# A change to a kernel

A Trainium2 kernel in raw Bass. Each change is traced through the code before it is run; then its result is given, and at the end why.

## The inputs

From the reference program:

~~~python
D_MODEL = 2048
BATCH = 1
SEQ = 256
DEPTH = 1
N_MIXERS = 3
HEAD_DIM = 64
N_HEADS = D_MODEL // HEAD_DIM
BRANCH = N_HEADS * HEAD_DIM
N_KV_A = N_HEADS // 8
KV_A = N_KV_A * HEAD_DIM
WINDOW = 128
BLOCK = 128
NORM_EPS = 1e-6
NEG = -1e30
A_COLS = BRANCH + 2 * KV_A + BRANCH
B_COLS = 4 * BRANCH
C_COLS = 4 * BRANCH + N_HEADS
HEAD_DIM_2 = 128
MOBA_HEADS = 8
MOBA_BLOCK = 256
MOBA_TOPK = 3
DSA_HEADS = 8
IDX_HEADS = 16
IDX_DIM = 64
DSA_TOPK_MAX = 256
D_FF = 4 * D_MODEL
ROPE_THETA = 10000.0
Q_CHUNK = 32
RMS_EPS = 1e-6
MOBA_W = MOBA_HEADS * HEAD_DIM_2
DSA_W = DSA_HEADS * HEAD_DIM_2
IN_SIZES = (3 * MOBA_W, 3 * DSA_W, IDX_HEADS * IDX_DIM, IDX_DIM, IDX_HEADS, D_MODEL, D_MODEL)
D_IN = 3 * MOBA_W + 3 * DSA_W + IDX_HEADS * IDX_DIM + IDX_DIM + IDX_HEADS + 2 * D_MODEL
_drawn_inputs = setup_inputs
def setup_inputs(seed=0):
    out = dict(first_inputs(seed))
    for name, value in second_inputs(seed + 1).items():
        if name != "x":
            out[name + "_2"] = value
    return out
def setup_inputs(seed=0):
    import zlib
    import numpy as np
    out = dict(_drawn_inputs(seed))
    spreads = {}
    factors = {'g_post': 2.715,
     'g_pre_mix_2': 2.948,
     'g_post_mix_2': 65.128,
     'g_pre_ffn_2': 69.134,
     'g_post_ffn_2': 120.921}
    for name, (base, spread) in spreads.items():
        noise = np.random.default_rng([zlib.crc32(name.encode()), seed]).standard_normal(out[name].shape)
        drawn = base * np.exp(spread * noise) if base else spread * noise
        out[name] = __import__('jax').numpy.asarray(drawn.astype(out[name].dtype))
    for name, factor in factors.items():
        out[name] = (out[name] * factor).astype(out[name].dtype)
    return out
~~~

## The kernel

This version passes the check below. Parts that the changes do not touch are left out, as marked.

~~~python
from contextlib import ExitStack
import numpy as np
import concourse.bass as bass
from concourse import mybir
F32 = mybir.dt.float32
F32R = mybir.dt.float32r
ALU = mybir.AluOpType
ACT = mybir.ActivationFunctionType
AX = mybir.AxisListType
P = 128
D = 2048
SEQ = 256
T = SEQ // P
KT = D // P
CH = 512
KG = 2
UNIT = KG * CH
SLOTS = 4
UPT = KT // KG
AHEAD = 3
EPS = 1e-6
# ... lines 22 to 29 left out
MASK_W = P + SEQ
# ... lines 31 to 39 left out
KI_COLS = IDX_DIM + IDX_HEADS
COL_GA = COL_KI + KI_COLS
COL_GB = COL_GA + D
SCALE_A = DH_A ** -0.5
# ... lines 44 to 50 left out
TURN_KV, TURN_Q, TURN_ZQ, TURN_Z_LAST, TURN_OUT = 0, 1, 2, 8, 9
TURN_QI, TURN_KI, TURN_QI_2, TURN_GRP, TURN_GATE, TURN_YAB, TURN_YAB_LAST = 13, 14, 15, 16, 28, 30, 39
TURN_WO, TURN_FF1, TURN_FF2, TURNS = 40, 44, 60, 76
CHUNK_GATE, CHUNK_YAB, CHUNK_WO, CHUNK_FF1 = 28, 30, 44, 48
CHUNKS = D // CH
STEPS = (2, 3, 4, 5, 6, 7, 8, 9, 10, 11)
SLOT_SUMS, SLOT_GATE, SLOT_TURN = 10, 12, 14
# ... lines 58 to 67 stand in the diff
C_DIST = C_ONE + P
C_CAUSAL = C_DIST + MASK_W
# ... lines 70 to 74 left out
CONSTS = C_SINI + T * IDX_DIM // 2
V_PRE, V_MIX, V_FFN, V_C = 0, KT, 2 * KT, 3 * KT
VECS = 4 * KT
SH1, SC1, GT1, SH2, SC2, GT2 = range(6)
# ... lines 79 to 90 left out
    for half, c_cos, c_sin in ((DH_2 // 2, C_COS, C_SIN), (IDX_DIM // 2, C_COSI, C_SINI)):
# ... lines 92 to 98 left out
def two_block_kernel(nc, x_in, x_t_in, w_in_a, w_out_a, w_ada, w_in_2, w_moba, w_dsa, w_o, w_ff1, w_ff2,
                     b_ada, g_post, g_post_mix, g_post_ffn, sinks, vecs_in, consts_in, out):
    ctx = ExitStack()
    with ctx:
        def sb(name, shape, dt=F32, on=ctx):
            return on.enter_context(nc.sbuf_tensor(name, shape, dt))
        def sem(name):
            return ctx.enter_context(nc.semaphore(name))
        sb("pad_operands", [P, PAD_OPERANDS])
        raw = sb("raw", [P, SLOTS, UNIT])
        w_hi = sb("w_hi", [P, SLOTS, UNIT], F32R)
        w_lo = sb("w_lo", [P, SLOTS, UNIT], F32R)
        x = sb("x", [P, T, D])
        h_hi = sb("h_hi", [P, KT, SEQ], F32R)
        h_lo = sb("h_lo", [P, KT, SEQ], F32R)
        post_gain = sb("post_gain", [P, D])
        acc_a = sb("acc_a", [P, D])
        acc_b = sb("acc_b", [P, D])
        ada_raw = sb("ada_raw", [P, 2, D // 2])
        consts = sb("consts", [P, CONSTS])
        vecs = sb("vecs", [P, VECS])
        cond = sb("cond", [P, KT])
        pre_gain = sb("pre_gain", [P, KT])
        pre_shift = sb("pre_shift", [P, KT])
        y_sq = sb("y_sq", [P, T, D // CH])
        y_var = sb("y_var", [P, T])
        y_rstd = sb("y_rstd", [P, T])
# ... lines 126 to 128 left out
        root_one = sb("root_one", [P, 1])
        ones_r = sb("ones_r", [P, P], F32R)
# ... lines 131 to 134 left out
        with ExitStack() as a:
# ... lines 136 to 144 left out
            s1 = sb("s1", [P, 2, MASK_W], on=a)
# ... lines 146 to 199 left out
        ones = consts[:, C_ONE:C_ONE + P]
        banks = [ctx.enter_context(nc.psum_tensor(f"bank{n}", [P, CH], F32)) for n in range(8)]
        PAIR_A, PAIR_B = 0, 1
# ... lines 203 to 206 left out
        raw_loaded = [sem(f"raw_loaded{s}") for s in range(SLOTS)]
        hi_ready = sem("hi_ready")
        lo_ready = sem("lo_ready")
        mm_done = sem("mm_done")
# ... lines 211 to 218 stand in the diff
        first_lo = sem("first_lo")
        zeros_ready = sem("zeros_ready")
        ident_loaded = sem("ident_loaded")
        consts_loaded = sem("consts_loaded")
# ... lines 223 to 229 left out
        cond_sig = sem("cond_sig")
        cond_ready = sem("cond_ready")
        ones_ready = sem("ones_ready")
# ... lines 233 to 238 left out
        y_squared = sem("y_squared")
        y_last = sem("y_last")
        y_scaled = sem("y_scaled")
        y_stat = sem("y_stat")
        y_root = sem("y_root")
        x_new = sem("x_new")
        x_squared = sem("x_squared")
        x_stat = sem("x_stat")
# ... lines 247 to 261 left out
        sink_scaled = sem("sink_scaled")
# ... lines 263 to 313 left out
        stored = sem("stored")
        H_NORM0, H_OUT, H_NORM1, H_WO, H_NORM2 = range(0, 5 * UPT, UPT)
# ... lines 316 to 322 stand in the diff
        TILE_FROM = UPT - SLOTS
        MOD_IN_TURN = 3
        MOD_IN_GAPS = (range(3, 15), range(15, 24), range(24, 2 * KT))
# ... lines 326 to 329 left out
        def gate_quarter(q):
            return acc_a[:, q * CH:(q + 1) * CH]
        X_STATS = (0, 3, 7)
        LAST_BANKS = [(t, half * KG + c) for t in range(T) for half in range(2) for c in range(KG)]
        w_a = w_in_a.rearrange("(k p) n -> p k n", p=P)
# ... lines 335 to 346 left out
        def unit_of(turn, s):
            return turn * UPT + s
# ... lines 349 to 354 left out
        def _(sp):
            def load(turn, s, src, first=False):
                if not first:
                    sp.wait_ge(lo_ready, unit_of(turn, s) - SLOTS + 1)
                dst = two(raw[:, s % SLOTS, :], src.shape[1])[:, :, 0:src.shape[2]]
                sp.dma_start(dst, src).then_inc(raw_loaded[s % SLOTS], 16)
# ... lines 361 to 363 left out
            def load_pair(turn, col):
                for s in range(UPT):
                    w, k = (w_m, s) if s < UPT // 2 else (w_d, s - UPT // 2)
                    load(turn, s, w[:, KG * k:KG * k + KG, bass.ds(col, CH)])
            x_tiles = x_in.rearrange("(t p) n -> p t n", p=P)
            def load_x(c):
                sp.dma_start(x[:, :, c * CH:(c + 1) * CH], x_tiles[:, :, c * CH:(c + 1) * CH])\
                    .then_inc(x_loaded[c], 16)
            x_cols = x_t_in.rearrange("p (k n) -> p k n", n=SEQ)
            def load_xt(n, k, tiles):
                sp.dma_start(x_t[:, k:k + tiles, :], x_cols[:, k:k + tiles, :]).then_inc(xt_loaded[n], 16)
# ... lines 375 to 392 stand in the diff
            load_chunk(TURN_Z_LAST, w_a, 2 * D + 2 * KV_COLS - CH)
            with sp.Fori(0, CHUNKS) as i:
                load_chunk(i + TURN_OUT, w_oa, i * CH)
            load_chunk(TURN_QI, w_2, COL_QI)
            for s in range(2 * UPT):
                k = KG * (s // 2)
                col, cols = (COL_QI + CH, CH) if s % 2 else (COL_KI, KI_COLS)
                load(TURN_KI, s, w_2[:, k:k + KG, col:col + cols])
            for half in range(2):
                with sp.Fori(0, 2) as b:
# ... lines 403 to 420 left out
            for t in range(T):
                for c in range(CHUNKS):
                    sp.wait_ge(x_new, (2 * T + t) * CHUNKS + c + 1)
                    sp.dma_start(out_tiles[:, t, c * CH:(c + 1) * CH], x[:, t, c * CH:(c + 1) * CH]).then_inc(stored, 16)
            sp.wait_ge(stored, 16 * T * CHUNKS)
        @block.gpsimd
        def _(pool):
            def clear_acc(acc):
                pool.memset(acc[:, :], 0.0).then_inc(acc_zero, 1)
            def start_acc(acc, part, n):
                pool.wait_ge(acc_zero, n + 1)
                pool.dma_start(acc[0:1, :], b_ada[:, part * D:(part + 1) * D]).then_inc(acc_init[n], 16)
# ... lines 433 to 435 left out
            def load_ada(m, slot, part, k, half, slots=2, first=False):
                if not first:
                    pool.wait_ge(ada_done, m - slots + 1)
                col = part * D + half * (D // 2)
                pool.dma_start(two(ada_slot(slot), 1), w_ad[:, bass.ds(k, 1), col:col + D // 2])\
# ... lines 441 to 443 left out
                    load_ada(m + n, n % 2, part, k + n // 2, n % 2)
            def load_first(m, n, part, k):
# ... lines 446 to 454 stand in the diff
                for n in units:
                    load_group(i, n + ADA_AHEAD)
# ... lines 457 to 460 left out
                pool.tensor_tensor(sum_lo[:, :], part, sum_hi[:, n % 2, :].bitcast(F32), ALU.subtract)\
                    .then_inc(sum_lo_ready, 1)
# ... lines 463 to 474 stand in the diff
                load_group(0, n)
            with pool.Fori(0, CHUNKS - 1) as i:
                load_ahead(i, range(12))
# ... lines 478 to 483 stand in the diff
            init_acc(acc_a, GT1, 2)
            init_acc(acc_b, SH2, 3)
# ... lines 486 to 508 left out
        def _(act):
            def split(turn, s, first=False):
                turn, s = turn + s // UPT, s % UPT
                act.wait_ge(raw_loaded[s % SLOTS], (turn * (UPT // SLOTS) + s // SLOTS + 1) * 16)
                if not first:
                    act.wait_ge(mm_done, unit_of(turn, s) - SLOTS + 1)
                act.activation(used(w_hi, turn, s), used(raw, turn, s), ACT.Copy).then_inc(hi_ready, 1)
# ... lines 516 to 520 left out
            def first_squares(t, c):
                act.wait_ge(x_loaded[c], 16)
                act.activation(y1[:, t, c * CH:(c + 1) * CH], x[:, t, c * CH:(c + 1) * CH], ACT.Square,
                               accum_out=x_sq_part[:, t, c:c + 1]).then_inc(x_squared, 1)
            def norm_root(r):
                act.wait_ge(x_stat, X_STATS[r] + 2)
                act.activation(x_rstd[:, :], x_sq[:, :], ACT.Sqrt).then_inc(x_root, 1)
            def norm_row(r):
                act.wait_ge(rstd_spread, r)
                act.activation(rstd_row[:, :], pair[PAIR_B][0][:, 0:SEQ], ACT.Copy).then_inc(rstd_row_ready, 1)
            def norm_hi(r, s):
# ... lines 532 to 535 left out
                for kk in range(KG):
                    k = KG * s + kk
                    act.wait_ge(n_scaled, KT * (r - 1) + k + 1)
                    act.activation(h_hi[:, k, :], norm_tmp[:, s % 2, kk * SEQ:(kk + 1) * SEQ], ACT.Identity,
                                   bias=pre_shift[:, k:k + 1]).then_inc(n_rounded, 1)
# ... lines 541 to 546 left out
                    if s + 2 < UPT:
                        norm_hi(r, s + 2)
            def first_hi_of(k):
# ... lines 550 to 556 stand in the diff
                for s in range(FIRST_BY_K):
# ... lines 558 to 579 stand in the diff
                    act.wait_ge(sum_rows, n - 1)
                act.activation(sum_hi[:, n % 2, :], part, ACT.Copy).then_inc(sum_hi_ready, 1)
            def round_gate(n, q):
                round_sum(SUMS_GATE[n] + q, gate_quarter(q), GATE_UNITS[n])
            def y_roots(r, t):
                act.wait_ge(y_stat, 2 * ((r - 1) * T + t) + 2)
                act.activation(y_rstd[:, t:t + 1], y_var[:, t:t + 1], ACT.Sqrt).then_inc(y_root, 1)
            def residual_turn(r, turn, p, chunk, n, scratch, y):
                for s in range(TILE_FROM + 1):
# ... lines 589 to 598 left out
            def round_h(src, s):
                act.activation(h_hi[:, KG * s:KG * s + KG, :], src[:, KG * s:KG * s + KG, :], ACT.Copy)\
                    .then_inc(h_hi_ready, 1)
            def chunk_result(t, turn, chunk):
                if t == 0:
                    act.wait_ge(front_done, chunk + 1)
                else:
                    act.wait_ge(mm_done, unit_of(turn, UPT))
            def square_y(p, t, turn, chunk, n, col, scratch):
                chunk_result(t, turn, chunk)
                act.wait_ge(y_squared, n)
# ... lines 610 to 628 stand in the diff
                               kv[:, 0:KV_COLS].rearrange("p (h d) -> p h d", h=KV_A).unsqueeze(2)
                               .to_broadcast([P, KV_A, 2, DH_A]), ACT.Copy, scale=x_rstd[:, t:t + 1]).then_inc(kv_tok, 1)
                act.activation(v1[:, t, :], kv[:, KV_COLS:2 * KV_COLS], ACT.Copy, scale=x_rstd[:, t:t + 1])\
                    .then_inc(evicted[PAIR_A][t], 1)
            def keep_q1(turn):
                for t in range(T):
                    chunk_result(t, turn, turn)
                    act.activation(q1_tok[:, t, :], pair[PAIR_B][t][:, :], ACT.Copy, scale=x_rstd[:, t:t + 1])\
                        .then_inc(evicted[PAIR_B][t], 1)
            def turn_q1(i):
# ... lines 639 to 644 left out
                act.activation(k1_cur[:, :], k1_t[:, bass.ds(i, 1), :], ACT.Copy).then_inc(kv_cur_ready, 1)
                act.activation(v1_cur[:, :, :], v1[:, :, bass.ds(i * DH_A, DH_A)], ACT.Copy).then_inc(kv_cur_ready, 1)
            def attn1_out(i, b):
                act.wait_ge(o1_ready, i * 2 + b + 1)
                act.activation(o_t[:, 2 * b:2 * b + 2, :], two(banks[OUTS][:, :]), ACT.Copy).then_inc(o1_kept, 1)
            def bias(i, j):
# ... lines 651 to 653 left out
                act.activation(bias1[:, j % 2, :], dist8, ACT.Copy, scale=slope_cur[:, j:j + 1]).then_inc(bias_ready, 1)
            def attn1(i, k):
                if k + 1 < GROUP_A:
                    bias(i, k + 1)
                if k < GROUP_A:
# ... lines 659 to 661 left out
                    act.activation(s1[:, k % 2, P:MASK_W], s1[:, k % 2, P:MASK_W], ACT.Exp, bias=neg_cur[:, k, 1:2],
                                   scale=SCALE_A, accum_out=l_cur[:, k, 1:2]).then_inc(p1_ready, 1)
# ... lines 664 to 669 left out
            def sink_share(i):
                act.wait_ge(l1_step, i * 3 + 1)
                act.activation(sink_e[:, :, :], sink_e[:, :, :], ACT.Exp).then_inc(sink_exp, 1)
# ... lines 673 to 678 left out
            def attn1_slot(i, n, steps, sums, gate):
                if n == 0:
                    bias(i, 0)
# ... lines 682 to 688 left out
                    z_sigmoid(i, i * 2 + TURN_ZQ)
                if n == gate:
# ... lines 691 to 701 stand in the diff
                    split(i * 2 + TURN_ZQ, s + AHEAD)
                    attn1_slot(i, s, STEPS, SLOT_SUMS, SLOT_GATE)
# ... lines 704 to 744 left out
            for s in range(2 * UPT):
# ... lines 746 to 748 left out
                if s == 2 * UPT - 2:
                    act.wait_ge(mm_done, unit_of(TURN_KI, s) + 1)
# ... lines 751 to 759 left out
            def attn2(g, k):
                if 1 <= k <= 4:
                    act.wait_ge(p2_turned, g * 4 + k)
                    act.activation(p2_t[:, :], banks[TURNED][:, 0:MASK_W], ACT.Copy).then_inc(p2_t_ready, 1)
                if k < 4:
# ... lines 765 to 767 left out
                    act.activation(s2[:, k % 2, P:MASK_W], s2[:, k % 2, P:MASK_W], ACT.Exp, bias=m2[:, k % 2, 1:2],
                                   scale=SCALE_2, accum_out=l2[:, k % 2, 1:2]).then_inc(p2_ready, 1)
# ... lines 770 to 773 left out
            def group_rest(g):
# ... lines 775 to 782 left out
                for t in range(T):
                    chunk_result(t, g * 3 + TURN_GRP + 2, g * 3 + TURN_GRP + 2)
                    act.activation(v2[:, t, :], pair[PAIR_B][t][:, :], ACT.Copy).then_inc(evicted[PAIR_B][t], 1)
# ... lines 786 to 903 left out
                for b in range(2):
                    ff2_turn(it * 2 + b, b)
# ... lines 906 to 917 stand in the diff
                turn, s = turn + s // UPT, s % UPT
                dve.wait_ge(hi_ready, unit_of(turn, s) + 1)
                dve.tensor_tensor(used(w_lo, turn, s), used(raw, turn, s), used(w_hi, turn, s).bitcast(F32),
                                  ALU.subtract).then_inc(lo_ready, 1)
            def add_ada(m, slot, acc, k, half, loads):
# ... lines 923 to 925 left out
                part = acc[:, half * (D // 2):(half + 1) * (D // 2)]
                dve.scalar_tensor_tensor(part, ada_slot(slot), cond[:, bass.ds(k, 1)], part, ALU.mult, ALU.add)\
# ... lines 928 to 930 left out
            def ada_first(m, n, acc, k):
                add_ada(m + n, n % 4, acc, k, n % 2, (m + n - n % 4) * 4 + 16)
            def y_stats(r, t, squares):
                n = 2 * ((r - 1) * T + t)
                dve.wait_ge(y_squared, squares)
                dve.tensor_reduce(y_var[:, t:t + 1], y_sq[:, t, :], AX.X, ALU.add).then_inc(y_stat, 1)
                dve.wait_ge(y_stat, n + 1)
                dve.tensor_scalar(y_var[:, t:t + 1], y_var[:, t:t + 1], 1.0 / D, EPS, ALU.mult, ALU.add)\
                    .then_inc(y_stat, 1)
            def add_residual(r, t, y):
                n = 2 * ((r - 1) * T + t)
                dve.wait_ge(y_root, n + 1)
                dve.reciprocal(y_rstd[:, t:t + 1], y_rstd[:, t:t + 1]).then_inc(y_root, 1)
                dve.wait_ge(y_root, n + 2)
                for c in range(CHUNKS):
                    piece = x[:, t, c * CH:(c + 1) * CH]
                    dve.scalar_tensor_tensor(piece, y[:, t, c * CH:(c + 1) * CH], y_rstd[:, t:t + 1], piece,
                                             ALU.mult, ALU.add).then_inc(x_new, 1)
# ... lines 949 to 964 left out
            def norm_stats(r):
                dve.wait_ge(x_squared, T * CHUNKS * (r + 1))
                dve.tensor_reduce(x_sq[:, :], x_sq_part[:, :, :], AX.X, ALU.add).then_inc(x_stat, 1)
                dve.wait_ge(x_stat, X_STATS[r] + 1)
                dve.tensor_scalar(x_sq[:, :], x_sq[:, :], 1.0 / D, EPS, ALU.mult, ALU.add).then_inc(x_stat, 1)
                dve.wait_ge(x_root, r + 1)
                dve.reciprocal(x_rstd[:, :], x_rstd[:, :]).then_inc(x_stat, 1)
                if r == 0:
                    return
                dve.wait_ge(x_stat, X_STATS[r] + 3)
                for t in range(T):
                    ins = dve.tensor_scalar(rstd_diag[:, t, :], ident, x_rstd[:, t:t + 1], None, ALU.mult)
                ins.then_inc(x_stat, 1)
            def norm_scale(r, s, gain):
# ... lines 979 to 983 left out
                for kk in range(KG):
# ... lines 985 to 987 left out
                    dve.scalar_tensor_tensor(norm_tmp[:, s % 2, cols], src, gain[:, k:k + 1], rstd_row[:, :],
                                             ALU.mult, ALU.mult).then_inc(n_scaled, 1)
            def norm_lo(r, s):
                for kk in range(KG):
                    k = KG * s + kk
                    dve.wait_ge(n_rounded, KT * r + k + 1)
                    src = norm_tmp[:, s % 2, kk * SEQ:(kk + 1) * SEQ]
                    ins = dve.scalar_tensor_tensor(h_lo[:, k, :], src, pre_shift[:, k:k + 1],
                                                   h_hi[:, k, :].bitcast(F32), ALU.add, ALU.subtract)
                ins.then_inc(h_lo_ready, 1)
            def first_lo_of(k):
                dve.wait_ge(n_rounded, k + 1)
                return dve.scalar_tensor_tensor(h_lo[:, k, :], x_t[:, k, :], vecs[:, V_PRE + k:V_PRE + k + 1],
                                                h_hi[:, k, :].bitcast(F32), ALU.mult, ALU.subtract)
            def first_turn(turn):
                for s in range(FIRST_BY_K):
# ... lines 1004 to 1009 stand in the diff
                for s in range(FIRST_BY_K, UPT + AHEAD):
                    if s < UPT:
# ... lines 1012 to 1029 left out
            def low_h(src, s, done):
                dve.wait_ge(h_hi_ready, done + s + 1)
                dve.tensor_tensor(h_lo[:, KG * s:KG * s + KG, :], src[:, KG * s:KG * s + KG, :],
                                  h_hi[:, KG * s:KG * s + KG, :].bitcast(F32), ALU.subtract).then_inc(h_lo_ready, 1)
            def read_mod(r):
# ... lines 1035 to 1037 left out
                dve.scalar_tensor_tensor(pre_gain[:, :], mod_bank(r)[:, 0:KT], 1.0, vecs[:, gain:gain + KT], ALU.add,
                                         ALU.mult).then_inc(mod_ready, 1)
                dve.wait_ge(mod_ready, 2 * r - 1)
            def read_rest(r):
                dve.wait_ge(mod_columns, 2 * r)
                dve.tensor_copy(pre_shift[:, MOD_READ:KT], rest_bank[:, KT + MOD_READ:2 * KT]).then_inc(mod_ready, 1)
                dve.wait_ge(mod_ready, 2 * r)
            def gate_gain(n, q, bank):
# ... lines 1046 to 1048 left out
                dve.tensor_tensor(part, banks[bank][:, :], part, ALU.mult).then_inc(gain_ready, 1)
            def chunk_result(t, turn, chunk):
                if t == 0:
                    dve.wait_ge(front_done, chunk + 1)
                else:
                    dve.wait_ge(mm_done, unit_of(turn, UPT))
            def scale_y(p, t, n, col, y):
                dve.wait_ge(y_squared, n)
                dve.tensor_tensor(y[:, t, col * CH:(col + 1) * CH], pair[p][t][:, :],
                                  post_gain[:, col * CH:(col + 1) * CH], ALU.mult).then_inc(evicted[p][t], 1)
            dve.sem_inc(s1_masked, 2)
            dve.sem_inc(o1_kept, 1)
            dve.sem_inc(y_tok_ready, T)
# ... lines 1062 to 1078 stand in the diff
                dve.tensor_copy(sink_cur[:, :], sink_sc[:, bass.ds(i * GROUP_A, GROUP_A)]).then_inc(heads_cur, 1)
            def attn1_scores(i, j):
# ... lines 1081 to 1087 left out
                for t, (c0, c1) in enumerate(((0, P), (P, MASK_W))):
                    ins = dve.tensor_tensor_reduce(s1[:, j % 2, c0:c1], banks[SCORES + j % 2][:, c0:c1],
# ... lines 1090 to 1100 left out
            def gate_z(i):
                for t in range(T):
                    dve.wait_ge(z_sig, i * T + t + 1)
                    dve.scalar_tensor_tensor(z_silu[:, t, :], pair[PAIR_A][t][:, :], x_rstd[:, t:t + 1], z_silu[:, t, :],
                                             ALU.mult, ALU.mult).then_inc(evicted[PAIR_A][t], 1)
            def gate_o(i):
                dve.wait_ge(sink_exp, i + 1)
                dve.tensor_tensor(l_cur[:, :, :], l_cur[:, :, :], sink_e[:, :, :], ALU.add).then_inc(l1_step, 1)
# ... lines 1109 to 1112 left out
                for t in range(T):
# ... lines 1114 to 1116 left out
                    dve.tensor_tensor(part, part, inv, ALU.mult).then_inc(o_gated, 1)
            def gate_turned(i):
                dve.wait_ge(o1_kept, i * 2 + 3)
                for t in range(T):
                    tokens = slice(t * P, (t + 1) * P)
                    dve.wait_ge(og_turned, i * T + T + t + 1)
                    dve.tensor_tensor(o_gated_t[:, bass.ds(i * 4, 4), tokens], two(banks[TURNED + t][:, :], 4),
                                      o_t[:, :, tokens], ALU.mult).then_inc(og_ready, 1)
            def attn1_slot(i, n, steps, sums, gate, turn):
# ... lines 1126 to 1128 left out
                split(turn, n % UPT + AHEAD)
                if n == sums:
# ... lines 1131 to 1159 stand in the diff
                        attn1_slot(last, UPT + s, STEPS_LAST, SUMS_LAST, GATE_LAST, TURN_OUT)
                    else:
                        split(TURN_OUT + n, s + AHEAD)
                    if n == 0:
                        if UPT + s == TURN_LAST:
                            gate_turned(last)
                            for k in (6, 7):
# ... lines 1167 to 1173 stand in the diff
                    scale_y((n + 1) % 2, t, n * T + t + 2, n, y1)
            residual_turn(1, TURN_QI - 1, PAIR_A, (7, 6), y1)
            def rope(src, dst, stepped, use, t, n, heads, half, cos0, sin0, copies=1):
                cols = heads * 2 * half
                cos = consts[:, cos0 + t * half:cos0 + (t + 1) * half]
                sin = consts[:, sin0 + t * half:sin0 + (t + 1) * half]
# ... lines 1180 to 1335 left out
            def gate_y(c):
# ... lines 1337 to 1341 left out
                for t in range(T):
                    dve.wait_ge(evicted[PAIR_A][t], c * 2 + 15)
                    dve.wait_ge(evicted[PAIR_B][t], c * 2 + 17)
                    dve.tensor_tensor(y_tok[:, t, :], y_tok[:, t, :], gate_b[:, t, :], ALU.add).then_inc(y_tok_ready, 1)
# ... lines 1346 to 1368 left out
            for n in range(CHUNKS - 1):
                for s in range(UPT):
# ... lines 1371 to 1374 left out
                    if s in ADA_WO[n]:
                        n_ada = ADA_WO_UNITS.index((n, s))
# ... lines 1377 to 1380 left out
            def square(p, use):
                for t in range(T):
                    dve.wait_ge(evicted[p][t], use + 1)
                    dve.tensor_tensor(f_tok[:, t, :], f_tok[:, t, :], f_tok[:, t, :], ALU.mult).then_inc(f_sq, 1)
# ... lines 1385 to 1400 left out
            def low_f(c, b):
                dve.wait_ge(f_hi_ready, c + 1)
                dve.tensor_tensor(h_lo[:, 4 * b:4 * b + 4, :], f_t[:, bass.ds(c * 4, 4), :],
                                  h_hi[:, 4 * b:4 * b + 4, :].bitcast(F32), ALU.subtract).then_inc(f_lo_ready, 1)
# ... lines 1405 to 1432 left out
            with dve.Fori(1, 7) as it:
                for b in range(2):
# ... lines 1435 to 1444 stand in the diff
                if c == CHUNKS - 1:
                    dve.wait_ge(y_scaled, n + 1)
                    add_residual(3, t, y2)
        @block.tensor
        def _(pe):
            def three(out_ap, hi, lo, rhs_hi, rhs_lo, start, stop):
                pe.matmul(out_ap, hi, rhs_hi, start=start, stop=False)
                pe.matmul(out_ap, hi, rhs_lo, start=False, stop=False)
                return pe.matmul(out_ap, lo, rhs_hi, start=False, stop=stop)
            def unit_tile(s, t, hi, lo, k0, p, first, last, cols=CH):
                for kk in range(KG):
                    w = slice(kk * CH, kk * CH + cols)
                    mm = three(pair[p][t][:, 0:cols], hi[:, k0 + kk, t * P:(t + 1) * P],
# ... lines 1458 to 1460 left out
            def unit(turn, s, hi, lo, k0, p, use, first, last, cols=CH):
                pe.wait_ge(lo_ready, unit_of(turn, s) + 1)
                for t in range(T):
                    if first and not (isinstance(use, int) and use == 0):
                        pe.wait_ge(evicted[p][t], use)
                    mm = unit_tile(s, t, hi, lo, k0, p, first, last, cols)
                    if last and t == 0:
                        mm.then_inc(front_done, 1)
                mm.then_inc(mm_done, 1)
# ... lines 1470 to 1478 left out
            def residual_turn(r, turn, p, use):
# ... lines 1480 to 1485 left out
                for t in range(T):
                    for s in range(TILE_FROM, UPT):
                        if t == 0:
                            pe.wait_ge(lo_ready, unit_of(turn, s) + 1)
                        mm = unit_tile(s, t, h_hi, h_lo, KG * s, p, False, s == UPT - 1)
                        if t == 0 and s == UPT - 1:
                            mm.then_inc(front_done, 1)
                        elif t:
                            mm.then_inc(mm_done, 1)
# ... lines 1495 to 1498 left out
            def norm_turned(r, s):
                pe.wait_ge(x_new, ((r - 1) * T + 1) * CHUNKS + KG * s * P // CH + 1)
                if s >= 4:
                    pe.wait_ge(n_scaled, KT * (r - 1) + KG * (s - 3))
# ... lines 1503 to 1508 left out
            def norm_turn(r, turn, p, use, h):
# ... lines 1510 to 1514 left out
                pe.wait_ge(x_stat, X_STATS[r] + 4)
# ... lines 1516 to 1526 left out
            def idle_products(n):
                for _ in range(n):
# ... lines 1529 to 1536 stand in the diff
                        w = slice(kk * CH, (kk + 1) * CH)
                        k = KG * s + kk
                        for t in range(T):
                            mm = three(pair[p][t][:, :], h_hi[:, k, t * P:(t + 1) * P], h_lo[:, k, t * P:(t + 1) * P],
                                       w_hi[:, s, w], w_lo[:, s, w], k == 0, False)
                    mm.then_inc(mm_done, 1)
                for s in range(FIRST_BY_K, UPT):
                    chunk_unit(turn, s, p, 0, H_NORM0)
            def rows(n, bank):
                if n == 0:
                    pe.wait_ge(ones_ready, 1)
                pe.wait_ge(sum_hi_ready, n + 1)
                pe.matmul(banks[bank][:, :], ones_r[:, :], sum_hi[:, n % 2, :], start=True, stop=False)
                pe.wait_ge(sum_lo_ready, n + 1)
                pe.matmul(banks[bank][:, :], ones_r[:, :], sum_lo[:, :], start=False, stop=True)\
# ... lines 1552 to 1554 left out
            pe.sem_inc(p1_turned, 2)
            pe.wait_ge(zeros_ready, 1)
            idle_products(WARM_FIRST)
# ... lines 1558 to 1564 stand in the diff
            def turn_q1(i):
                pe.wait_ge(og_ready, i * T + T)
                for t in range(T):
# ... lines 1568 to 1658 left out
            def key_unit(s):
# ... lines 1660 to 1662 left out
                for kk in range(KG):
                    w = slice(kk * CH, kk * CH + KI_COLS)
                    k = KG * (s // 2) + kk
                    mm = three(pair[PAIR_B][0][0:KI_COLS, 0:SEQ], w_hi[:, s % SLOTS, w], w_lo[:, s % SLOTS, w],
# ... lines 1667 to 1794 left out
            def ff2_half(s, t, b, start=False, stop=False):
                k = 4 * b + s // 2
                for cc in range(KG):
                    w = slice(cc * CH, (cc + 1) * CH)
                    mm = three(banks[t * CHUNKS + s % 2 * KG + cc][:, :], h_hi[:, k, t * P:(t + 1) * P],
                               h_lo[:, k, t * P:(t + 1) * P], w_hi[:, s % SLOTS, w], w_lo[:, s % SLOTS, w],
                               start and s < 2, stop and s >= UPT - 2)
                return mm
            def ff2_turn(c, b, first_unit=0, units=UPT):
                pe.wait_ge(f_lo_ready, c + 1)
                for s in range(first_unit, units):
                    pe.wait_ge(lo_ready, unit_of(c + TURN_FF2, s) + 1)
                    for t in range(T):
                        mm = ff2_half(s, t, b)
                    mm.then_inc(mm_done, 1)
# ... lines 1810 to 1812 left out
            pe.wait_ge(lo_ready, unit_of(TURN_FF2, 0) + 1)
            ff2_half(0, 0, 0, start=True)
            gate_sums(3)
            pe.wait_ge(lo_ready, unit_of(TURN_FF2, 1) + 1)
# ... lines 1817 to 1821 left out
            ff2_half(0, 1, 0, start=True).then_inc(mm_done, 1)
            for t in range(T):
                pe.wait_ge(f_t_ready[t], D_FF // CH)
            ff2_half(1, 1, 0, start=True).then_inc(mm_done, 1)
            ff2_turn(0, 0, 2)
            ff2_turn(1, 1)
            with pe.Fori(1, 7) as it:
                for b in range(2):
# ... lines 1830 to 1842 stand in the diff
           g_pre_ffn_2, g_post_ffn_2, w_ff1_2, w_ff2_2):
    import concourse.bacc as bacc
    from concourse.bass_utils import run_bass_kernel_spmd
    def columns(v):
        return np.asarray(v).reshape(KT, P).T
    arrays = {
        "x": np.asarray(x)[0],
        "x_t": np.asarray(x)[0].T.reshape(KT, P, SEQ).transpose(1, 0, 2).reshape(P, KT * SEQ),
# ... lines 1851 to 1874 left out
~~~

## The check

Each version is built for the chip and then run in the instruction-level simulator with its race detector on. The run must end, and the outputs must be finite and agree with the reference within bounds. A version can fail by a data race, a semaphore race, a deadlock, NaN or inf, wrong values, a read of memory that it has not written, or a refusal by the build. The simulator fills memory that was never written with NaN and refuses most reads of bytes that still belong to an earlier tile.

## Change 1, to the kernel above

~~~diff
--- before.py
+++ after.py
@@ -58,10 +58,11 @@
 STEPS_LAST = (2, 3, 4, 5, 6, 7, 8, 9, 10, 10)
 SUMS_LAST, GATE_LAST, TURN_LAST = 10, 10, 12
 ADA_FIRST, ADA_AHEAD = 64, 2
-FIRST_BY_K = 2
-WARM_FIRST, WARM_NEXT = 11, 3
-X_AFTER = {4: (0,), 5: (1,), 6: (2,), 7: (3,)}
-SQUARES_AT = {4: ((0, 0),), 5: ((1, 0), (0, 1)), 6: ((1, 1), (0, 2)), 7: ((1, 2), (0, 3), (1, 3))}
+FIRST_BY_K = 3
+WARM_FIRST = 11
+X_AFTER, X_AFTER_Q = {6: 0, 7: 1}, {0: 2, 1: 3}
+SQUARES_AT = {5: ((0, 0), (1, 0)), 6: ((0, 1), (1, 1)), 7: ((0, 2),)}
+SQUARES_AT_Q = {0: ((1, 2),), 1: ((0, 3), (1, 3))}
 INDEX_AT = {2: (0, 1), 3: (2, 3), 4: (4, 5, 6, 7), 5: (8, 9), 6: (10, 11, 12, 13), 7: (14, 15)}
 C_ID = 0
 C_ONE = C_ID + P
@@ -211,8 +212,7 @@
         front_done = sem("front_done")
         evicted = [[sem(f"evicted_{'ab'[p]}{t}") for t in range(T)] for p in range(2)]
         x_loaded = [sem(f"x_loaded{c}") for c in range(CHUNKS)]
-        xt_loaded = ([sem(f"xt_loaded{k}") for k in range(KG * FIRST_BY_K)] +
-                     [sem(f"xt_loaded_unit{s}") for s in range(FIRST_BY_K, UPT)])
+        xt_loaded = [sem(f"xt_loaded{k}") for k in range(KG)] + [sem(f"xt_loaded_unit{s}") for s in range(1, UPT)]
         first_loaded = [sem(f"first_loaded{s}") for s in range(FIRST_BY_K)]
         first_hi = sem("first_hi")
         first_h = sem("first_h")
@@ -316,7 +316,7 @@
         MOD_UNITS = (None, 64, 160)
         SUMS_GATE = (0, 4)
         GATE_UNITS = (96, 192)
-        ADA_OUT = (range(4, 8), range(1, 8), range(0, 5))
+        ADA_OUT = (range(4, 8), range(0, 8), range(0, 8))
         ADA_WO = (range(1, 7), range(1, 7), range(0, 4))
         ADA_OUT_UNITS = [(n, s) for n, slots in enumerate(ADA_OUT) for s in slots]
         ADA_WO_UNITS = [(n, s) for n, slots in enumerate(ADA_WO) for s in slots]
@@ -375,18 +375,24 @@
             for s in range(FIRST_BY_K):
                 for kk in range(KG):
                     k = KG * s + kk
-                    load_xt(k, k, 1)
+                    if s == 0:
+                        load_xt(k, k, 1)
+                    elif kk == 0:
+                        load_xt(s + 1, k, KG)
                     sp.dma_start(raw[:, s, kk * CH:(kk + 1) * CH], w_in_a[k * P:(k + 1) * P, D:D + CH])\
                         .then_inc(raw_loaded[s] if kk else first_loaded[s], 16)
             for s in range(FIRST_BY_K, UPT):
-                load_xt(KG * FIRST_BY_K + s - FIRST_BY_K, KG * s, KG)
+                load_xt(s + 1, KG * s, KG)
                 load(TURN_KV, s, w_a[:, KG * s:KG * s + KG, D:D + CH], s < SLOTS)
-                for c in X_AFTER.get(s, ()):
-                    load_x(c)
+                if s in X_AFTER:
+                    load_x(X_AFTER[s])
             for s in range(UPT):
-                if s == SLOTS:
+                load(TURN_Q, s, w_a[:, KG * s:KG * s + KG, 0:CH])
+                if s in X_AFTER_Q:
+                    load_x(X_AFTER_Q[s])
+                if s == 2:
+                    sp.dma_start(consts[:, 0:C_DIST], consts_in[:, 0:C_DIST]).then_inc(ident_loaded, 16)
                     sp.dma_start(consts[:, C_DIST:CONSTS], consts_in[:, C_DIST:CONSTS]).then_inc(consts_loaded, 16)
-                load(TURN_Q, s, w_a[:, KG * s:KG * s + KG, 0:CH])
             with sp.Fori(0, CHUNKS - 1) as i:
                 load_chunk(i * 2 + TURN_ZQ, w_a, i * CH + D + 2 * KV_COLS)
                 load_chunk(i * 2 + TURN_ZQ + 1, w_a, i * CH + CH)
@@ -446,9 +452,9 @@
                 load_ada(m + n, n % 4, part, k + n // 2, n % 2, 4, isinstance(m, int) and m + n < 4)
             def load_group(i, n):
                 if n < 4 or n >= 12:
-                    load_first(i * 12 + 8, n, SH1, i * 2 + (2 - 6 if n >= 12 else 0))
+                    load_first(i * 12 + 4, n, SH1, i * 2 + (2 - 6 if n >= 12 else 0))
                 else:
-                    load_first(i * 12 + 8, n, SC1, i * 4 + 2)
+                    load_first(i * 12 + 4, n, SC1, i * 4)
             def load_gain(n, g):
                 pool.dma_start(post_gain[:, :], g.partition_broadcast(P)).then_inc(gain_loaded[n], 16)
             def load_ahead(i, units):
@@ -463,12 +469,12 @@
             pool.memset(s1[:, 0, 0:P], 0.0).then_inc(zeros_ready, 1)
             clear_acc(acc_a)
             clear_acc(acc_b)
-            pool.wait_ge(xt_loaded[KG * FIRST_BY_K + 1], 16)
+            pool.wait_ge(xt_loaded[SLOTS + 1], 16)
             pool.dma_start(sink[:, :], sinks.partition_broadcast(P)).then_inc(sink_loaded, 16)
             start_acc(acc_a, SC1, 0)
             start_acc(acc_b, SH1, 1)
             pool.wait_ge(x_loaded[CHUNKS - 1], 16)
-            for n in range(UPT):
+            for n in range(UPT // 2):
                 load_first(0, n, SC1, 0)
             pool.wait_ge(consts_loaded, 16)
             for n in range(ADA_AHEAD):
@@ -478,6 +484,8 @@
             load_ahead(CHUNKS - 1, range(4 - ADA_AHEAD))
             pool.wait_ge(h_lo_ready, H_NORM0 + UPT)
             load_gain(0, g_post)
+            for n in range(UPT // 2):
+                load_first(44, n, SC1, 14)
             for n in range(2 * UPT):
                 load_first(48, n, SH1, 8)
             pool.wait_ge(mod_ready, 2)
@@ -550,7 +558,7 @@
                 act.activation(h_hi[:, k, :], x_t[:, k, :], ACT.Copy, scale=vecs[:, V_PRE + k:V_PRE + k + 1])\
                     .then_inc(n_rounded, 1)
             def first_norm(s):
-                act.wait_ge(xt_loaded[KG * FIRST_BY_K + s - FIRST_BY_K], 16)
+                act.wait_ge(xt_loaded[s + 1], 16)
                 for k in range(KG * s, KG * s + KG):
                     first_hi_of(k)
             def first_turn(turn):
@@ -558,22 +566,22 @@
                     for kk in range(KG):
                         k = KG * s + kk
                         w = slice(kk * CH, (kk + 1) * CH)
-                        act.wait_ge(xt_loaded[k], 16)
+                        act.wait_ge(xt_loaded[k if s == 0 else s + 1], 16)
                         first_hi_of(k)
+                        if k == 0:
+                            act.activation(cond[:, :], vecs[:, V_C:V_C + KT], ACT.Sigmoid).then_inc(cond_sig, 1)
                         act.wait_ge(raw_loaded[s] if kk else first_loaded[s], 16)
                         act.activation(w_hi[:, s, w], raw[:, s, w], ACT.Copy).then_inc(hi_ready if kk else first_hi, 1)
-                for s in range(FIRST_BY_K, AHEAD):
-                    first_norm(s)
-                    split(turn, s, True)
                 for s in range(UPT):
                     if s + AHEAD < UPT:
                         first_norm(s + AHEAD)
                     split(turn, s + AHEAD, s + AHEAD < SLOTS)
                     for t, c in SQUARES_AT.get(s, ()):
                         first_squares(t, c)
-                act.activation(cond[:, :], vecs[:, V_C:V_C + KT], ACT.Sigmoid).then_inc(cond_sig, 1)
+            def load_exp():
+                act.activation(root_one[:, :], root_one[:, :], ACT.Exp)
             def load_sqrt():
-                act.activation(root_one[:, :], ones[:, 0:1], ACT.Sqrt)
+                act.activation(root_one[:, :], root_one[:, :], ACT.Sqrt)
             def round_sum(n, part, units):
                 act.wait_ge(ada_done, units)
                 if n >= 2:
@@ -610,19 +618,15 @@
                 act.activation(scratch[:, :], pair[p][t][:, :], ACT.Square, accum_out=y_sq[:, t, col:col + 1])\
                     .then_inc(y_squared, 1)
             act.dma_start(vecs[:, :], vecs_in).then_inc(vecs_loaded, 16)
-            act.dma_start(consts[:, 0:C_DIST], consts_in[:, 0:C_DIST]).then_inc(ident_loaded, 16)
             act.sem_inc(y_squared, 1)
             act.sem_inc(og_ready, T)
             act.wait_ge(zeros_ready, 1)
-            act.activation(root_one[:, :], s1[:, 0, 0:1], ACT.Copy)
+            act.activation(root_one[:, :], s1[:, 0, 0:1], ACT.Sigmoid)
             act.wait_ge(vecs_loaded, 16)
             first_turn(TURN_KV)
-            act.wait_ge(ident_loaded, 16)
-            act.activation(ones_r[:, :], ones, ACT.Copy).then_inc(ones_ready, 1)
-            load_sqrt()
-            norm_root(0)
-            act.wait_ge(x_stat, 3)
-            for t in range(T):
+            def keep_kv(t):
+                if t == 0:
+                    act.wait_ge(x_stat, 3)
                 chunk_result(t, TURN_KV, 0)
                 kv = pair[PAIR_A][t][:, :]
                 act.activation(q1_tok[:, t, :].rearrange("p (h r d) -> p h r d", h=KV_A, r=2),
@@ -691,11 +695,23 @@
                     attn1_out(i, 1)
             for s in range(UPT):
                 split(TURN_Q, s + AHEAD)
-                if s == 5:
+                for t, c in SQUARES_AT_Q.get(s, ()):
+                    first_squares(t, c)
+                if s == 2:
+                    load_sqrt()
+                    norm_root(0)
+                if s == 3:
+                    act.wait_ge(ident_loaded, 16)
+                    act.activation(ones_r[:, :], ones, ACT.Copy).then_inc(ones_ready, 1)
+                if s in (3, 4):
+                    keep_kv(s - 3)
+                if s == 6:
                     for t in range(T):
                         act.wait_ge(k1_turned, t + 1)
                         act.activation(k1_t[:, :, t * P:t * P + P], two(banks[TURNED + t][:, :], KV_A), ACT.Copy)\
                             .then_inc(k1_ready, 1)
+                if s == UPT - 1:
+                    load_exp()
             keep_q1(TURN_Q)
             with act.Fori(0, CHUNKS - 1) as i:
                 for s in range(UPT):
@@ -906,12 +922,15 @@
             ff2_turn(14, 0)
             ff2_turn(15, 1, last=True)
             for n, (t, c) in enumerate(LAST_BANKS):
-                act.wait_ge(y_last, n // KG + 1)
+                act.wait_ge(y_last, n + 1)
                 act.wait_ge(y_squared, 4 * CHUNKS + n + 1)
                 act.activation(f_tok[:, 0, :], banks[t * CHUNKS + c][:, :], ACT.Square, accum_out=y_sq[:, t, c:c + 1])\
                     .then_inc(y_squared, 1)
-                if n % CHUNKS == CHUNKS - 1:
-                    y_roots(3, t)
+                if c == CHUNKS - 1:
+                    act.wait_ge(y_squared, 4 * CHUNKS + n + 2)
+                    act.wait_ge(y_stat, 4 * T + 2 * t + 2)
+                    act.activation(y_rstd[:, t:t + 1], y_sq[:, t, c:c + 1], ACT.Sqrt, bias=y_var[:, t:t + 1],
+                                   scale=1.0 / D).then_inc(y_root, 1)
         @block.vector
         def _(dve):
             def split(turn, s):
@@ -1004,6 +1023,10 @@
                     for kk in range(KG):
                         w = slice(kk * CH, (kk + 1) * CH)
                         first_lo_of(KG * s + kk).then_inc(h_lo_ready if kk else first_h, 1)
+                        if s == 0 and kk == 0:
+                            dve.wait_ge(cond_sig, 1)
+                            dve.tensor_tensor(cond[:, :], cond[:, :], vecs[:, V_C:V_C + KT], ALU.mult)\
+                                .then_inc(cond_ready, 1)
                         dve.wait_ge(hi_ready if kk else first_hi, s + 1)
                         dve.tensor_tensor(w_lo[:, s, w], raw[:, s, w], w_hi[:, s, w].bitcast(F32), ALU.subtract)\
                             .then_inc(lo_ready if kk else first_lo, 1)
@@ -1062,17 +1085,11 @@
             dve.sem_inc(o2_kept, 1)
             dve.wait_ge(vecs_loaded, 16)
             first_turn(TURN_KV)
-            dve.wait_ge(cond_sig, 1)
-            dve.tensor_tensor(cond[:, :], cond[:, :], vecs[:, V_C:V_C + KT], ALU.mult).then_inc(cond_ready, 1)
-            norm_stats(0)
-            dve.wait_ge(x_stat, 3)
             dve.wait_ge(cond_ready, 1)
             for n in range(2):
                 dve.wait_ge(acc_init[n], 16)
             dve.wait_ge(sink_loaded, 16)
             dve.tensor_scalar(sink_sc[:, :], sink[:, :], 1.0 / SCALE_A, None, ALU.mult).then_inc(sink_scaled, 1)
-            dve.wait_ge(consts_loaded, 16)
-            dve.wait_ge(sink_scaled, 1)
             def set_heads(i):
                 dve.tensor_copy(slope_cur[:, :], consts[:, bass.ds(i * GROUP_A + C_SLOPE, GROUP_A)])
                 dve.tensor_copy(sink_raw_cur[:, :], sink[:, bass.ds(i * GROUP_A, GROUP_A)])
@@ -1131,29 +1148,35 @@
                     sums1(i)
                 if n == gate:
                     gate_o(i)
-            set_heads(0)
             for s in range(UPT):
                 split(TURN_Q, s + AHEAD)
-                ada_first(0, s, acc_a, s // 2)
+                if s == 2:
+                    norm_stats(0)
+                if s == 6:
+                    dve.wait_ge(consts_loaded, 16)
+                    dve.wait_ge(sink_scaled, 1)
+                    set_heads(0)
+                if s % 2:
+                    ada_first(0, s // 2, acc_a, s // 4)
             with dve.Fori(0, CHUNKS - 1) as i:
                 for s in range(UPT):
                     attn1_slot(i, s, STEPS, SLOT_SUMS, SLOT_GATE, i * 2 + TURN_ZQ)
                     if s >= 4:
-                        ada_first(i * 12 + 8, s - 4, acc_b, i * 2 + (s - 4) // 2)
+                        ada_first(i * 12 + 4, s - 4, acc_b, i * 2 + (s - 4) // 2)
                 for s in range(UPT):
                     attn1_slot(i, UPT + s, STEPS, SLOT_SUMS, SLOT_GATE, i * 2 + TURN_ZQ + 1)
                     if UPT + s == SLOT_GATE:
                         set_heads(i + 1)
                     if UPT + s == SLOT_TURN + 1:
                         gate_turned(i)
-                    ada_first(i * 12 + 12, s, acc_a, i * 4 + 4 + s // 2)
+                    ada_first(i * 12 + 8, s, acc_a, i * 4 + 2 + s // 2)
             last = CHUNKS - 1
             for s in range(UPT):
                 attn1_slot(last, s, STEPS_LAST, SUMS_LAST, GATE_LAST, TURN_Z_LAST)
                 if s >= 2:
                     low_h(o_gated_t, s - 2, 0)
                 if s >= 4:
-                    ada_first(44, s - 4, acc_b, 6 + (s - 4) // 2)
+                    ada_first(40, s - 4, acc_b, 6 + (s - 4) // 2)
             for n in range(CHUNKS - 1):
                 for s in range(UPT):
                     if n == 0:
@@ -1167,7 +1190,10 @@
                                 low_h(o_gated_t, k, 0)
                     if s in ADA_OUT[n]:
                         n_ada = ADA_OUT_UNITS.index((n, s))
-                        ada_first(48, n_ada, acc_b, 8 + n_ada // 2)
+                        if n_ada < 4:
+                            ada_first(44, n_ada, acc_a, 14 + n_ada // 2)
+                        else:
+                            ada_first(48, n_ada - 4, acc_b, 8 + (n_ada - 4) // 2)
                 if n == 0:
                     dve.wait_ge(gain_loaded[0], 16)
                 for t in range(T):
@@ -1435,10 +1461,17 @@
                     ff2_turn(it * 2 + b, b)
             ff2_turn(14, 0)
             ff2_turn(15, 1, last=True)
+            def last_stats(t, squares):
+                n = 2 * (2 * T + t)
+                dve.wait_ge(y_squared, squares)
+                dve.tensor_reduce(y_var[:, t:t + 1], y_sq[:, t, 0:CHUNKS - 1], AX.X, ALU.add).then_inc(y_stat, 1)
+                dve.wait_ge(y_stat, n + 1)
+                dve.tensor_scalar(y_var[:, t:t + 1], y_var[:, t:t + 1], 1.0 / D, EPS, ALU.mult, ALU.add)\
+                    .then_inc(y_stat, 1)
             dve.wait_ge(gain_ready, 8)
             for n, (t, c) in enumerate(LAST_BANKS):
                 if c == CHUNKS - 1:
-                    y_stats(3, t, 2 * T * CHUNKS + n + 2)
+                    last_stats(t, 2 * T * CHUNKS + n + 1)
                 dve.wait_ge(y_squared, 2 * T * CHUNKS + n + 2)
                 dve.tensor_tensor(y2[:, t, c * CH:(c + 1) * CH], banks[t * CHUNKS + c][:, :],
                                   post_gain[:, c * CH:(c + 1) * CH], ALU.mult).then_inc(y_scaled, 1)
@@ -1529,8 +1562,6 @@
                     pe.matmul(banks[OUTS][:, 0:P], s1[:, 0, 0:P], s1[:, 0, 0:P], start=True, stop=True)
             def first_turn(turn, p):
                 for s in range(FIRST_BY_K):
-                    if s:
-                        idle_products(WARM_NEXT)
                     for kk in range(KG):
                         pe.wait_ge(h_lo_ready if kk else first_h, s + 1)
                         pe.wait_ge(lo_ready if kk else first_lo, s + 1)
@@ -1558,7 +1589,8 @@
             first_turn(TURN_KV, PAIR_A)
             for s in range(UPT):
                 chunk_unit(TURN_Q, s, PAIR_B, 0)
-                if s == 4:
+                if s == 5:
+                    pe.wait_ge(ident_loaded, 16)
                     for t in range(T):
                         pe.wait_ge(kv_tok, t + 1)
                         turn_rows(q1_tok, t, KV_A, banks[TURNED + t], k1_turned)
@@ -1830,13 +1862,23 @@
                     ff2_turn(it * 2 + b, b)
             ff2_turn(14, 0)
             ff2_turn(15, 1, units=TILE_FROM)
-            for t in range(T):
-                for s in range(TILE_FROM, UPT):
-                    if t == 0:
-                        pe.wait_ge(lo_ready, unit_of(TURNS - 1, s) + 1)
-                    mm = ff2_half(s, t, 1, stop=True)
+            def last_bank(s, t, cc):
+                k = 4 + s // 2
+                w = slice(cc * CH, (cc + 1) * CH)
+                return three(banks[t * CHUNKS + s % 2 * KG + cc][:, :], h_hi[:, k, t * P:(t + 1) * P],
+                             h_lo[:, k, t * P:(t + 1) * P], w_hi[:, s % SLOTS, w], w_lo[:, s % SLOTS, w],
+                             False, s >= UPT - 2)
+            for s in range(TILE_FROM, UPT):
+                pe.wait_ge(lo_ready, unit_of(TURNS - 1, s) + 1)
+                for cc in range(KG):
+                    mm = last_bank(s, 0, cc)
                     if s >= UPT - 2:
                         mm.then_inc(y_last, 1)
+            for half in range(2):
+                for cc in range(KG):
+                    for s in range(TILE_FROM + half, UPT, 2):
+                        mm = last_bank(s, T - 1, cc)
+                    mm.then_inc(y_last, 1)
 _OUT = (1, SEQ, D)
 def kernel(x, g_pre, g_post, w_in_a, w_out_a, sinks_a, w_in_b, w_out_b, w_in_c, b_f_c, w_out_c, c_2,
            w_ada_2, b_ada_2, g_pre_mix_2, g_post_mix_2, w_in_2, w_moba_out_2, w_dsa_out_2, w_o_2,
~~~

### Trace

**Step 1, the hunks in order.**
- Constants: `FIRST_BY_K` 2 to 3, `WARM_NEXT` gone, x loads and squares respread over TURN_KV and TURN_Q.
- `xt_loaded`: 2 + 7 semaphores.
- `ADA_OUT`: 20 slots instead of 16.
- SP: xt loads for units 1 and 2 are paired; x loads 2 and 3 and both `consts` DMAs move into TURN_Q.
- Pool: SC1 units 0 to 3 first, group base `i*12+4`, plus units 44 to 47.
- ACT: early `cond` sigmoid, `load_exp`, in-place `load_sqrt`, `keep_kv` moved into TURN_Q, k1 copy at s=6.
- DVE: `cond` product, `norm_stats(0)` and `set_heads(0)` moved, ada indices renumbered.
- Tail (ACT, DVE, PE): `y_last` per bank, `last_stats`, `last_bank`.

**Step 2, xt indices.** The list has 9 entries. SP loads s=0 into `xt_loaded[0]` and `[1]`, and s=1..7 into `[s+1]` = 2..8, each with KG tiles. ACT waits `xt_loaded[k if s == 0 else s + 1]`, and `first_norm(s)` waits `[s+1]`. Each semaphore gets exactly 16. Pool's `xt_loaded[SLOTS + 1]` is index 5, unit 4, which exists. Indices agree.

**Step 3, first units by k.** Units 0, 1, 2 use raw slots 0, 1, 2. `raw_loaded[2]` gets 16 once, from kk=1, and `first_loaded` now has three entries. With FIRST_BY_K = AHEAD = 3 the removed ACT loop was empty. ACT continues with units 3..10, and DVE's `range(FIRST_BY_K, UPT + AHEAD)` is also 3..10. On PE, `first_turn` does 0..2 with one `mm_done` each, then 3..7. `WARM_NEXT`'s only printed use is deleted.

**Step 4, can the moved x loads deadlock?** SP's load of unit 8 waits `lo_ready` >= 5, then issues x 2; unit 9 waits 6, then x 3; unit 10 waits 7, then both `consts` DMAs. ACT at s=7 of KV splits unit 10, whose load already stands behind x 2 and x 3. The squares are two at 5, two at 6, one at 7, then one at Q0 and two at Q1: eight distinct (t, c), matching `T * CHUNKS * (r + 1)` = 8. No wait here depends on something behind it.

**Step 5, TURN_Q across the engines.** At s=2 ACT splits unit 13 (`mm_done` >= 10, PE units to 9), then `norm_root(0)` waits `x_stat` >= 2. DVE at s=2 splits unit 13, waits `x_squared` 8, reaches `x_stat` 2, then waits `x_root` 1, which ACT gives. The reciprocal makes `x_stat` 3. ACT at s=3 splits unit 14 (`mm_done` 11), writes `ones_r` and runs `keep_kv(0)`; at s=4 it splits unit 15 (`mm_done` 12) and runs `keep_kv(1)`. PE reaches its `kv_tok` wait only after unit 13. ACT at s=6 splits unit 17, needing `mm_done` 14, which unit 13 supplies before that wait, and then waits `k1_turned`. `keep_q1` overwrites `q1_tok` after `k1_turned` 2, so PE's reads are finished.

**Step 6, removed waits.** DVE lost `dve.wait_ge(x_stat, 3)`. Is `gate_z`'s read of `x_rstd` on the same engine unguarded? It waits `z_sig`, which ACT increments after its own `x_stat` 3 wait in `keep_kv`, so the reciprocal has completed. Readers of `consts`: ACT's `ones` has its `ident_loaded` wait, PE gained one, and DVE waits `consts_loaded` before `set_heads(0)`. Later `ident` reads on DVE come behind PE and ACT work that waited. The waits in left-out lines 651 to 653 are unseen, though `slope_cur` there comes from `set_heads`.

**Step 7, `root_one` and `cond`.** The sigmoid of the zeroed `s1` writes 0.5 before any `load_sqrt`. The in-place read in `load_sqrt` is on the same engine without its own wait; the Trainium skill's VectorE page warns that a same-engine read-after-write needs a semaphore. Between the two, ACT waits `mm_done` values that depend on later ACT increments (`hi_ready`), and its queue is FIFO, as the PSUM page states. Between `load_sqrt` and `load_exp` stands the wait `x_stat` 3, fed by `x_root`. The values stay positive and finite. `cond`: ACT increments `cond_sig` right after tile 0, DVE waits 1 and multiplies in place; `cond_ready` is still waited before the first ada.

**Step 8, ada units by hand.**
- Start: Pool units 0..3, SC1 k 0,0,1,1. DVE at s=1,3,5,7 calls `ada_first(0, s // 2, acc_a, s // 4)`: the same.
- i=0: Pool units 4..7 SH1 k 0,1; units 8..15 SC1 k = n//2 = 2..5. DVE: 4 + (s-4), and 8 + s with k 2 + s//2. Slots are (4+s)%4 = s%4.
- i=2: SC1 units 32..39, k 10..13. n=12 and 13 give unit 40 and 41, k = 2*2-4+6 = 6.
- Last: units 42, 43 SH1 k 7, matching `ada_first(40, ...)`.
- 44..47 SC1 k 14, 15; 48..63 SH1 k 8..15. ADA_OUT gives 4+8+8 = 20 slots: n_ada 0..3 to base 44, the rest to 48 + n_ada - 4.

Total 64 = `ADA_FIRST`, and every base is a multiple of 4, so thresholds `(m + n - n % 4) * 4 + 16` hold. Unit 0's load sits behind `x_loaded[3]`, issued by SP at `lo_ready` 6, long before DVE's s=1.

The final ada now falls at n=2, s=7 rather than s=4. Could `ada_done` 64 be awaited before DVE is given a split needed there? The placement of that wait is left out; `MOD_IN_TURN = 3` and the loop to `CHUNKS - 1` suggest the following residual turn. This remains open.

**Step 9, PE tail.** t=0: s=6 finishes banks 0, 1 and s=7 banks 2, 3, so `y_last` is 1..4. t=1: half 0 runs s=4,6 for bank 4 then bank 5; half 1 runs s=5,7 for banks 6, 7: 5..8. This is `LAST_BANKS` order, so ACT's `n + 1` is exact. Stationary slots 0..3 hold units 4..7 throughout. `k = 4 + s // 2` equals the old formula at b=1. ACT reads a bank only after its last matmul, so there is no bank collision; DVE reads it after that bank's square.

**Step 10, last statistics.** Before n=0 `y_squared` is 1 + 16 = 17. For t=0 (n=3) DVE waits 20: squares 0..2 done, reduced over columns 0..2; `y_stat` goes 8 to 9 to 10. ACT after its fourth square waits 21 and `y_stat` 10, then computes Sqrt(y_sq/D + y_var) with the EPS in `y_var`. For t=1: 24, then 25 and `y_stat` 12. A float scale and a [128,1] fp32 bias are legal for ACTIVATE. ACT still raises `y_root` once per t, so `add_residual` meets n+1. Columns of `y_sq` written meanwhile are disjoint.

**Step 11, weighing.** No printed line yields a fault. The riskiest new access is ACT's read of `y_sq[:, t, c:c + 1]` just after its own write, closed by `act.wait_ge(y_squared, 4 * CHUNKS + n + 2)`. The remaining doubts are the unseen placement of the 64-unit wait and the hidden aliasing of `y1`. The forecast is that the version passes.

Verdict before the run: it passes the check (chance of passing: 80 in 100).

### Result

The version passed the check. It also gave the right result on a Trainium2 chip.

## Why change 1 passed

A near version read memory that it had not written, or went out of bounds:

~~~text
RuntimeError: Attempt to read data for sbuf tensor y_sq (id: 22) accessed memory that's uninitialized
~~~

From that version to this one:

~~~diff
--- before.py
+++ after.py
@@ -580,7 +580,7 @@
                         first_squares(t, c)
             def load_exp():
-                act.activation(root_one[:, :], ones[:, 0:1], ACT.Exp)
+                act.activation(root_one[:, :], root_one[:, :], ACT.Exp)
             def load_sqrt():
-                act.activation(root_one[:, :], y_sq[:, 0, 0:1], ACT.Sqrt)
+                act.activation(root_one[:, :], root_one[:, :], ACT.Sqrt)
             def round_sum(n, part, units):
                 act.wait_ge(ada_done, units)
~~~

`load_sqrt` and `load_exp` write only `root_one`, and no printed line uses that value for anything else. Even so, their operand must already have been written. This change moves `load_sqrt()` to `s == 2` of the TURN_Q loop. The earlier kernel called it after `act.wait_ge(ident_loaded, 16)`, which protected its read of `ones[:, 0:1]`. Now that wait stands at `s == 3`, so `load_sqrt()` comes ahead of it.

The passing version reads `root_one` itself. Its writer is `act.activation(root_one[:, :], s1[:, 0, 0:1], ACT.Sigmoid)`, ahead of `first_turn(TURN_KV)` on the same engine. That line in turn reads `s1` after `act.wait_ge(zeros_ready, 1)`, which follows Pool's memset.

The near version read `y_sq[:, 0, 0:1]` instead. The message names `y_sq` as uninitialized. The printed writers of `y_sq` are the `accum_out` of the y squares, which use the results of later turns, so nothing had filled it at `s == 2`. The message does not name the instruction, but of the two lines that differ only the one in `load_sqrt` read `y_sq`, and the version without that read passed. The near `load_exp` read `ones` at `s == UPT - 1`, after the `ident_loaded` wait, so it is not the cause.

The deciding rule is the stated check: for an activation such as this one, a read of memory never written is refused, even if the result is unused. What the near version does on a chip was not run.

The trace in hindsight. The forecast was right. Step 7 decided it: it found the Sigmoid of the zeroed `s1` writing `root_one` before any `load_sqrt`. Step 11 then ranked the last `y_sq` read as riskiest, while the near version failed over an early one.

Two details are false, without effect on the verdict. Step 1 says that both `consts` DMAs move into TURN_Q, but the DMA of `consts[:, C_DIST:CONSTS]` already stood in that loop at `s == SLOTS` and only moves to `s == 2`; the other one comes from ACT's queue. Step 9 calls the weight slots stationary, but `three` passes `w_hi` and `w_lo` as the moving operand, and the stationary one is `h_hi` or `h_lo`. The counts are right. The 64 ada units, the 20 `ADA_OUT` slots, `mm_done` 10, 11, 12 and 14, and the tail's `y_squared` 20, 21, 24 and 25 all hold.

The pass settles step 8's open doubt about the wait for `ada_done` 64: the run ended. Step 8's guess about where that wait stands, and step 11's doubt over `y1`, rested on left-out lines.

To carry over. When a dummy activation that preloads a table is moved earlier, check who writes its operand before the new position; a read whose result is never used still counts as a read of unwritten memory in this check.
